# A change to a kernel

A Trainium2 kernel in raw Bass. Each change is traced through the code before it is run; then its result is given, and at the end why.

## The inputs

From the reference program:

~~~python
D_MODEL = 1024
BATCH = 1
SEQ = 512
DEPTH = 1
DEC_BATCH = 8
DEC_SEQ = 4
PAST_LEN = 2048
PAGE_SIZE = 128
HEAD_DIM = 64
POOL_WINDOWS = (2, 4, 8, 16)
POOL_GROUP = D_MODEL // 16
POOL_WIDTH = POOL_GROUP * len(POOL_WINDOWS)
POOL_BUF = max(POOL_WINDOWS) - 1
NSA_HEADS = D_MODEL // 128
NSA_KV_HEADS = 2
NSA_HPG = NSA_HEADS // NSA_KV_HEADS
NSA_WIDTH = NSA_HEADS * HEAD_DIM
KV_WIDTH = 2 * NSA_KV_HEADS * HEAD_DIM
CMP_BLOCK = 32
CMP_STRIDE = 16
SLC_BLOCK = 64
SLC_TOPK = 16
WINDOW = 512
SEL_Q_BLOCK = 32
WIN_Q_BLOCK = 128
MEM_TOKENS = 256
MEM_HEADS = 4
MEM_WIDTH = MEM_HEADS * HEAD_DIM
NUM_BUCKETS = 32
MAX_DISTANCE = 128
N_EXPERTS = 32
TOP_K = 4
D_FF = D_MODEL
SWIGLU_ALPHA = 1.702
SWIGLU_LIMIT = 7.0
MOE_BLOCK = 64
N_BRANCH = 3
EPS = 1e-6
IN_SPLITS = (POOL_WIDTH, NSA_WIDTH, MEM_WIDTH, KV_WIDTH, KV_WIDTH, KV_WIDTH, 3 * NSA_HEADS, N_BRANCH * D_MODEL)
D_IN = sum(IN_SPLITS)
SCALE = HEAD_DIM ** -0.5
kernel_name = "hybrid_pool_nsa_memxattn_moe_step"
~~~

The reference program's inputs, by name, type and shape:

~~~text
x_prompt: float32 [1, 512, 1024]
x_sample: float32 [8, 4, 1024]
cache_cmp_kv: float32 [1, 160, 128, 2, 2, 64]
cache_slc_kv: float32 [1, 160, 128, 2, 2, 64]
cache_win_kv: float32 [1, 8, 512, 2, 2, 64]
cache_mem_kv: float32 [1, 8, 256, 2, 4, 64]
state_pool: float32 [1, 8, 15, 256]
page_table: int32 [8, 16]
mem_prompt: float32 [1, 256, 1024]
rel_bias: float32 [32, 8]
norm1_g: float32 [1, 1024]
w_in: float32 [1, 1024, 4888]
nsa_qk_norm: float32 [1, 4, 64]
mem_qk_norm: float32 [1, 2, 64]
cmp_w: float32 [1, 2, 32, 64, 64]
cmp_pe: float32 [1, 2, 32, 64]
pool_w: float32 [1, 4, 64, 64]
pool_scale: float32 [1, 256]
mem_norm_g: float32 [1, 1024]
w_mem_kv: float32 [1, 1024, 512]
w_up_pool: float32 [1, 256, 1024]
w_up_nsa: float32 [1, 512, 1024]
w_up_mem: float32 [1, 256, 1024]
w_out: float32 [1, 1024, 1024]
norm2_g: float32 [1, 1024]
router_w: float32 [1, 1024, 32]
router_b: float32 [1, 32]
w_gu: float32 [1, 32, 1024, 2048]
b_gu: float32 [1, 32, 2048]
w_down: float32 [1, 32, 1024, 1024]
b_down: float32 [1, 32, 1024]
~~~

## The kernel

This version passes the check below. Parts that the changes do not touch are left out, as marked.

~~~python
import math
from contextlib import ExitStack
import numpy as np
import concourse.bass as bass
from concourse import mybir
F32 = mybir.dt.float32
BF16 = mybir.dt.bfloat16
I32 = mybir.dt.int32
U32 = mybir.dt.uint32
ALU = mybir.AluOpType
ACT = mybir.ActivationFunctionType
AX = mybir.AxisListType.X
# ... lines 13 to 17 left out
NT = 5
ROWS = [128, 128, 128, 128, 32]
KD = D // 128
# ... lines 21 to 36 left out
WTOK = 1560
# ... lines 38 to 55 left out
def shape_constants():
# ... lines 57 to 72 left out
    c["c_before"] = np.triu(np.ones((128, 128), np.float32), 1)
# ... lines 74 to 126 left out
def lay_out(a):
# ... lines 128 to 138 left out
    f["w_tok"] = np.concatenate([q, w[:, qm0:c0], w[:, s0:s0 + 128], w[:, w0:w0 + 128], w[:, c0:s0],
# ... lines 140 to 191 left out
def build_program(nc, i, o, stop_after=99):
    ctx = ExitStack()
    with ctx:
        of_phase = []
        def sem(name):
            of_phase.append(nc.alloc_semaphore(name=name))
            return of_phase[-1]
# ... lines 199 to 207 left out
        psum = ctx.enter_context(nc.psum_tensor("psum", [128, 8, 512], F32))
# ... lines 209 to 222 left out
        def bank(b, n=1):
            return psum[:, b] if n == 1 else psum[:, b:b + n]
        ident = take(128)
        ones = take(128)
# ... lines 227 to 231 left out
        sumsq, root, rinv = take(8), take(8), take(8)
# ... lines 233 to 238 left out
        hT = take(KD, NTOK)
        gates = take(NT, 24)
        oT_at = cursor[0]
        oT_nsa = take(4, NTOK)
        oT_mem = take(2, NTOK)
        oT_pool = take(2, NTOK)
        tail_base = cursor[0]
        qT = take(4, NTOK)
        qmT = take(2, NTOK)
        ksT = take(NTOK)
        kwT = take(NTOK)
        kmT = take(2, MEM)
        v_slc = take(NT, 128)
        v_win = take(NT, 128)
        zm = take(2, 512)
        kcT = take(NS + 1, 128)
        v_cmp = take(NS + 1, 128)
        phase_base = cursor[0]
        mT = take(KD, MEM)
        w_tok = take(KD, WTOK)
        w_mem = take(KD, 512)
        w_u_at = cursor[0]
        w_u = take(KD, 256)
        mem = take(2, D)
        xT = take(2, D)
        zt = arena[:, oT_at:oT_at + 2 * WTOK].rearrange("p (b n) -> p b n", b=2)
        zsq = take(D)
        gain_rows = take(1408)
        ss16, rt16, ri16 = take(16), take(16), take(16)
# ... lines 268 to 274 stand in the diff
        table = [arena[:, a:a + BIASL] for a in at_words]
        scr_desc = scratch("scr_desc", [8, 128 * BIASL])
        cursor[0] = phase_base
        page_row = take(NS * PAGES, dt=U32)
        after_pages = cursor[0]
        u_prompt = take(2, 16 + NP_TOK)
        u_sample = take(2, NS, 16 + TS)
        sum_a = take(2, 16 + NP_TOK)
        sum_b = take(2, 16 + NP_TOK)
        ssum_a = take(2, NS, 16 + TS)
        ssum_b = take(2, NS, 16 + TS)
        dT = take(2, NTOK)
        inv_count = take(2, NP_TOK)
        w_pool = take(2, 128)
        hist = take(256)
        u_rows = take(2, 256)
        u_new = take(2, NS * TS)
        early_base = cursor[0]
        gain_kc = take(128)
        w_cmp = take(2, 8, 128)
        pe_cmp = take(2, 8, 2)
        sub_rows = take(2, ROWF)
        early_end = cursor[0]
        assert early_end <= w_u_at
        s_cw = lasting("s_cw")
        s_pg = sem("s_pg")
        s_ix = sem("s_ix")
        page_list = sub_rows[:, 1, 0:NS * PAGES].bitcast(I32)
        s_sub = [lasting(f"s_sub{n}") for n in range(3)]
        s_subw = [lasting(f"s_subw{n}") for n in range(3)]
        s_const = sem("s_const")
        s_gain = sem("s_gain")
        s_rel, s_rp = sem("s_rel"), sem("s_rp")
# ... lines 308 to 313 stand in the diff
        s_pool = sem("s_pool")
        s_root = sem("s_root")
        s_gc = sem("s_gc")
        s_xT = [sem(f"s_xT{n}") for n in range(7)]
        s_xn = sem("s_xn")
        s_fix = sem("s_fix")
        s_tp = sem("s_tp")
        s_hT = sem("s_hT")
        s_zp = sem("s_zp")
        s_ze = sem("s_ze")
        s_sq = sem("s_sq")
        s_ss = sem("s_ss")
        s_rt = sem("s_rt")
        s_zn = sem("s_zn")
        s_vc = sem("s_vc")
        s_gn = sem("s_gn")
        s_zo = [sem(f"s_zo{n}") for n in range(2)]
        s_mo = sem("s_mo")
        s_tq = sem("s_tq")
        s_te = sem("s_te")
        s_cp = sem("s_cp")
        s_up = sem("s_up")
        s_ue = sem("s_ue")
        s_pl = sem("s_pl")
        s_uz = sem("s_uz")
        s_ht = sem("s_ht")
        s_he = sem("s_he")
        s_uo = sem("s_uo")
        s_dT = sem("s_dT")
# ... lines 343 to 354 left out
        rows_of = lambda n: ROWS[n] if n < NT else 128
        src = lambda n: x[0:rows_of(n), n, :] if n < NT else mem[:, n - NT, :]
        dstT = lambda n: hT[:, :, 128 * n:128 * n + rows_of(n)] if n < NT else mT[:, :, 128 * (n - NT):128 * (n - NT) + 128]
# ... lines 358 to 374 left out
        def bf16_parts(link, pool, parts, rest, part_f32):
            for part in range(3):
                q = slice(32 * part, 32 * part + 32)
# ... lines 378 to 386 left out
        SP_PAGES, ACT_PAGES, POOL_PAGES = range(0, 7), range(7, 10), range(10, PAGES)
        def load_page(eng, dst, table, s, pg, sem):
            at = PAGES * s + pg
            first = eng.value_load(page_row[0:1, at:at + 1], min_val=0, max_val=n_rows - 128)
            eng.dma_start(dst, i[table][bass.ds(first, 128)]).then_inc(sem, 16)
        def gather_page(pool, dst, table, s, pg, sem):
            at = PAGES * s + pg
            pool.indirect_dma_start(dst, None, i[table], bass.IndirectOffsetOnAxis(page_row[:, at:at + 1], 0)).then_inc(sem, 16)
        def load_sub(eng, s, pgs):
            for pg in pgs:
                load_page(eng, page_of(sub_buf(s), pg), "cache_cmp", s, pg, s_sub[s % 3])
        def gather_sub(pool, s):
            for pg in POOL_PAGES:
                gather_page(pool, page_of(sub_buf(s), pg), "cache_cmp", s, pg, s_subw[s % 3])
        with nc.Block() as block:
            @block.sync
            def _(sp):
                def load_x(n):
                    r = rows_of(n)
                    from_ = i["x_all"][128 * n:128 * n + r] if n < NT else i["mem"][128 * (n - NT):128 * (n - NT) + 128]
                    sp.dma_start(src(n), from_).then_inc(s_x[n], 16)
                def load_turned(n):
                    r = rows_of(n)
                    if n >= 2:
                        sp.wait_ge(s_hT, n - 1)
                    sp.dma_start(xT[:, n % 2, 0:KD * r], i["x_turned"][n, :, 0:KD * r]).then_inc(s_xT[n], 16)
                w = i["w_tok"].rearrange("(k p) n -> p k n", p=128)
                def load_w_tok(c):
                    a, b = CH[c]
# ... lines 416 to 422 stand in the diff
                load_x(1)
                load_turned(1)
                load_w_tok(1)
                for part in range(3):
                    sp.dma_start(rel_rest[32 * part:32 * part + 32], i["rel_bias"]).then_inc(s_rel, 16)
                for c in range(2, 4):
                    load_w_tok(c)
                sp.dma_start(gain_rows, i["gain_rows"].partition_broadcast(128).rearrange("p a n -> p (a n)")
                             ).then_inc(s_gain, 16)
                for n in range(2, 7):
                    load_x(n)
                for n in range(2, 4):
                    load_turned(n)
                sp.dma_start(w_mem, i["w_mem"].rearrange("(k p) n -> p k n", p=128)).then_inc(s_wmem, 16)
                sp.dma_start(w_u, i["w_u"].rearrange("(k p) n -> p k n", p=128)).then_inc(s_wmem, 16)
                sp.dma_start(desc_b[0:97].bitcast(I32), i["c_dist_desc"]).then_inc(s_oh, 16)
                sp.dma_start(asc_b[0:97].bitcast(I32), i["c_dist_asc"]).then_inc(s_oh, 16)
                sp.dma_start(out_ws[:, 0:508], i["cache_win"][:, 4:512]).then_inc(s_cp, 16)
                sp.dma_start(out_ps[:, 0:11], i["state_pool"][:, 4:15]).then_inc(s_cp, 16)
                load_turned(4)
                for n in range(NT):
                    r = ROWS[n]
                    z = zt[0:r, n % 2]
                    sp.wait_ge(s_zn, n + 1)
                    sp.wait_ge(s_ze, 4 * n + 4)
                    if n < 4:
                        oc, os_, ow = tok_rows(out_cp, n), tok_rows(out_sp, n), tok_rows(out_wp, n)
                        sp.dma_start(ow[:, 0:128], z[:, 896:1024]).then_inc(s_zo[n % 2], 16)
                        sp.dma_start(ow[:, 128:256], z[:, 1408:1536]).then_inc(s_zo[n % 2], 16)
# ... lines 452 to 462 left out
                sp.dma_start(out_mp.rearrange("(m p) c -> p m c", p=128), zm).then_inc(s_mo, 16)
                sp.wait_ge(s_zp, 22)
                sp.dma_start(page_list, i["page_list"].partition_broadcast(128).rearrange("p a n -> p (a n)")).then_inc(s_pg, 16)
                sp.dma_start(inv_count, i["c_inv_count"].rearrange("p (k t) -> p k t", k=2)).then_inc(s_pl, 16)
                sp.dma_start(w_pool, i["w_pool"].rearrange("k p n -> p k n")).then_inc(s_pl, 16)
                sp.dma_start(hist[0:120], i["state_pool"].rearrange("s t c -> (s t) c")).then_inc(s_pl, 16)
                sp.dma_start(w_cmp, i["w_cmp"].rearrange("p (c j m) -> p c j m", c=2, j=8)).then_inc(s_cw, 16)
                sp.dma_start(pe_cmp, i["pe_cmp"].rearrange("p (c j r) -> p c j r", c=2, j=8)).then_inc(s_cw, 16)
                sp.dma_start(gain_kc, i["gain_rows"][:, 1280:1408].partition_broadcast(128)
                             .rearrange("p a n -> p (a n)")).then_inc(s_cw, 16)
                sp.wait_ge(s_ix, 1)
                load_sub(sp, 0, range(0, 10))
                for h in range(NH):
                    if h in BY_DVE:
                        sp.wait_ge(s_td, BY_DVE.index(h) + 1)
                    else:
                        sp.wait_ge(s_ta, by_act(h))
                    sp.dma_start(scr_desc[h].rearrange("(p m) -> p m", p=128), table[h]).then_inc(s_tw, 16)
                    load_sub(sp, 1, range(h + h // 3, h + 1 + (h + 1) // 3) if h < 7 else range(9, 10))
                sp.wait_ge(s_he, 4)
                sp.dma_start(out_pp, u_rows[0:15, 0]).then_inc(s_uo, 16)
                sp.dma_start(out_ps[:, 11:15], u_rows[0:32, 1]).then_inc(s_uo, 16)
                sp.wait_ge(s_zo[0], 16 * 15)
                sp.wait_ge(s_zo[1], 16 * 10)
                sp.wait_ge(s_mo, 16)
                sp.wait_ge(s_cp, 32)
                sp.wait_ge(s_uo, 32)
                sp.wait_ge(s_tw, 16 * NH)
            @block.scalar
# ... lines 492 to 498 stand in the diff
                    act.activation(root[0:r, n:n + 1], sumsq[0:r, n:n + 1], ACT.Sqrt, bias=eps[0:r],
                                   scale=1.0 / D).then_inc(s_root, 1)
                def evacuate(n):
                    r = ROWS[n]
                    if n >= 2:
                        act.wait_ge(s_zo[n % 2], 80 * (n // 2))
                        act.wait_ge(s_tq, 2 * n - 2)
                        act.wait_ge(s_vc, n - 1)
                    if n == NT - 1:
                        act.wait_ge(s_zp, 4 * n + 3)
                        for j in range(4):
                            ins = act.activation(zt[0:r, n % 2, 384 * j:384 * j + 384], bank(2)[32 * j:32 * j + 32, 0:384], ACT.Copy)
                            if j:
                                ins.then_inc(s_ze, 1)
                    for c, (a, b) in enumerate(CH):
                        if n == NT - 1 and c < 3:
                            continue
                        act.wait_ge(s_zp, 4 * n + c + 1)
                        if n == 0:
                            act.wait_ge(s_xn, 1)
                            act.activation(zt[0:r, 0, a:b], bank(2 + c)[0:r, 0:b - a], ACT.Copy, scale=rinv[0:r, 0:1]).then_inc(s_ze, 1)
                        else:
                            act.activation(zt[0:r, n % 2, a:b], bank(2 + c)[0:r, 0:b - a], ACT.Copy).then_inc(s_ze, 1)
                def evacuate_mem(m):
                    act.wait_ge(s_zp, 21 + m)
                    act.activation(zm[:, m], bank(2 + m), ACT.Copy).then_inc(s_ze, 1)
                def roots(n):
                    r = rows_of(n)
                    act.wait_ge(s_ss, n + 1)
                    act.activation(rt16[0:r], ss16[0:r], ACT.Sqrt, bias=eps[0:r], scale=1.0 / HD).then_inc(s_rt, 1)
                def heads_out(n):
                    r = ROWS[n]
                    t = slice(128 * n, 128 * n + r)
                    act.wait_ge(s_tq, 2 * n + 1)
                    act.activation(qT[:, :, t], bank(6)[:, 0:4 * r].rearrange("p (a b) -> p a b", a=4), ACT.Copy,
                                   scale=QSCALE).then_inc(s_te, 1)
                    act.wait_ge(s_tq, 2 * n + 2)
                    b7 = bank(7)[:, 0:4 * r].rearrange("p (a b) -> p a b", a=4)
                    act.activation(qmT[:, :, t], b7[:, 0:2], ACT.Copy, scale=QSCALE).then_inc(s_te, 1)
                    act.activation(ksT[:, t], b7[:, 2], ACT.Copy).then_inc(s_te, 1)
                    act.activation(kwT[:, t], b7[:, 3], ACT.Copy).then_inc(s_te, 1)
                def keys_out(m):
# ... lines 541 to 548 stand in the diff
                    if n >= 2:
                        heads_out(n - 2)
                for m in range(2):
                    evacuate_mem(m)
                    roots(NT + m)
                    heads_out(NT - 2 + m)
                for m in range(2):
                    keys_out(m)
                def table_out(h):
                    act.wait_ge(s_tb, h + 1)
                    act.activation(table[h], table_psum(h), ACT.Copy).then_inc(s_ta, 1)
                act.wait_ge(s_uz, 1)
                for k in range(2):
                    act.wait_ge(s_up, 2 * k + 1)
                    act.activation(u_prompt[:, k, 16:16 + HALF], bank(2 + 2 * k)[:, 0:HALF], ACT.Copy).then_inc(s_ue, 1)
                    if k == 0:
                        act.wait_ge(s_bc, 1)
                        act.activation(bias_cmp_p.rearrange("p h m -> p m h"),
                                       bank(0)[:, 0:8 * SHIFTS].rearrange("p (m h) -> p m h", h=8), ACT.Copy).then_inc(s_bce, 1)
                    act.wait_ge(s_up, 2 * k + 2)
                    b = bank(3 + 2 * k)
                    act.activation(u_prompt[:, k, 16 + HALF:], b[:, 0:NP_TOK - HALF], ACT.Copy).then_inc(s_ue, 1)
                    act.activation(u_sample[:, k, :, 16:], b[:, NP_TOK - HALF:HALF].rearrange("p (s t) -> p s t", t=TS),
                                   ACT.Copy).then_inc(s_ue, 1)
                    act.activation(u_new[:, k], b[:, NP_TOK - HALF:HALF], ACT.Copy).then_inc(s_ue, 1)
                    for h in (1, 3, 4) if k == 0 else (5, 6, 7):
                        table_out(h)
                for k in range(2):
                    act.wait_ge(s_ht, k + 1)
                    act.activation(u_sample[:, k, :, 1:16], bank(6 + k)[:, 0:120].rearrange("p (s t) -> p s t", t=15),
                                   ACT.Copy).then_inc(s_he, 1)
                act.wait_ge(s_ht, 3)
                act.activation(u_rows[0:15, 0], bank(0)[0:15, 0:256], ACT.Copy).then_inc(s_he, 1)
                act.wait_ge(s_ht, 4)
                act.activation(u_rows[0:32, 1], bank(1)[0:32, 0:256], ACT.Copy).then_inc(s_he, 1)
                for h in range(2):
                    for k in range(2):
                        act.wait_ge(s_pp, 2 * h + k + 1)
                        act.activation(oT_pool[:, k, h * HALF:(h + 1) * HALF], bank(2 + 2 * k + h)[:, 0:HALF], ACT.Copy,
                                       scale=psc[:, k:k + 1]).then_inc(s_po, 1)
            @block.vector
            def _(dve):
                link = linked(dve, s_dve, [0])
                dve.memset(ones, 1.0).then_inc(s_ones, 1)
                dve.memset(eps, EPS).then_inc(s_ones, 1)
                dve.memset(rel_parts[96:97], NEG).then_inc(s_r97, 1)
                def norm(n):
# ... lines 596 to 606 stand in the diff
                    dve.tensor_tensor(dstT(n), xT[:, n % 2].rearrange("p (k t) -> p k t", k=KD),
                                      g1c.unsqueeze(2).to_broadcast([128, KD, 128]), ALU.mult).then_inc(s_hT, 1)
# ... lines 609 to 626 stand in the diff
                    heads = 16 if n < NT else 4
                    z = zt[0:r, n % 2, 0:D] if n < NT else zm[:, n - NT, 0:256]
                    g = gain_rows[0:r, 0:D] if n < NT else gain_rows[0:r, D:D + 256]
                    zh = z.rearrange("p (h d) -> p h d", d=HD)
                    dve.wait_ge(s_sq, n + 1)
                    dve.tensor_reduce(ss16[0:r, 0:heads], zsq[0:r, 0:heads * HD].rearrange("p (h d) -> p h d", d=HD),
                                      AX, ALU.add).then_inc(s_ss, 1)
                    dve.wait_ge(s_rt, n + 1)
                    link(dve.reciprocal(ri16[0:r, 0:heads], rt16[0:r, 0:heads]))
# ... lines 636 to 654 stand in the diff
                dve.wait_ge(s_zp, 22)
                dve.memset(u_prompt[:, :, 0:16], 0.0).then_inc(s_uz, 1)
                dve.wait_ge(s_rp, 12)
                dve.wait_ge(s_r97, 1)
                dve.tensor_copy(rel97[0:97], rel_parts[0:97].unsqueeze(2).to_broadcast([97, 8, 128])).then_inc(s_r97, 1)
                dve.wait_ge(s_pg, 16)
                dve.tensor_scalar(page_row, page_list, float(PAGE), cols[:, 0:1], ALU.mult, ALU.add).then_inc(s_ix, 1)
                for h in BY_DVE:
                    dve.wait_ge(s_tb, h + 1)
                    dve.tensor_copy(table[h], table_psum(h)).then_inc(s_td, 1)
                dve.wait_ge(s_pl, 48)
                dve.wait_ge(s_uz, 1)
                us, sa, sb_ = u_sample, ssum_a, ssum_b
                W = 16 + NP_TOK
                WS = 16 + TS
                for k in range(2):
                    u, a, b = u_prompt[:, k], sum_a[:, k], sum_b[:, k]
                    dve.wait_ge(s_ue, 4 * k + 4)
                    link(dve.tensor_tensor(a[:, 1:W], u[:, 1:W], u[:, 0:W - 1], ALU.add))
                    link(dve.tensor_tensor(b[:, 3:W], a[:, 3:W], a[:, 1:W - 2], ALU.add))
                    if k:
                        link(dve.tensor_tensor(a[:, 7:W], b[:, 7:W], b[:, 3:W - 4], ALU.add))
                        link(dve.tensor_tensor(b[:, 15:W], a[:, 15:W], a[:, 7:W - 8], ALU.add))
                    link(dve.tensor_copy(a[64:128, 16:W], b[64:128, 16:W]))
                    link(dve.tensor_tensor(a[:, 16:W], a[:, 16:W], inv_count[:, k], ALU.mult))
                    dve.tensor_tensor(dT[:, k, 0:NP_TOK], a[:, 16:W], u[:, 16:W], ALU.subtract).then_inc(s_dT, 1)
                dve.wait_ge(s_he, 2)
                for k in range(2):
                    x_, y_, z_ = us[:, k], sa[:, k], sb_[:, k]
# ... lines 684 to 691 left out
                    for h in range(2):
                        q = slice(64 * h, 64 * h + 64)
                        link(dve.tensor_scalar(z_[q, :, 16:WS], y_[q, :, 16:WS], 1.0 / (2, 4, 8, 16)[2 * k + h], None, ALU.mult))
                    dve.tensor_tensor(dT[:, k, NP_TOK:].rearrange("p (s t) -> p s t", t=TS), z_[:, :, 16:WS],
                                      x_[:, :, 16:WS], ALU.subtract).then_inc(s_dT, 1)
            @block.gpsimd
            def _(pool):
                pool.wait_ge(s_rel, 48)
                bf16_parts(linked(pool, s_rp, [0]), pool, rel_parts, rel_rest, rel_part)
                for n in range(NT + 2):
                    r = rows_of(n)
                    if n:
                        pool.wait_ge(s_ss, n)
                    if n == 0:
                        pool.wait_ge(s_root, 7)
                    if n < NT:
                        pool.wait_ge(s_ze, 4 * n + 2)
                        z = zt[0:r, n % 2, 0:D]
                        pool.tensor_tensor(zsq[0:r], z, z, ALU.mult).then_inc(s_sq, 1)
                        pool.wait_ge(s_ze, 4 * n + 3)
                        pool.tensor_copy(v_slc[0:r, n], zt[0:r, n % 2, 1280:1408])
                        pool.tensor_copy(v_win[0:r, n], zt[0:r, n % 2, 1408:1536]).then_inc(s_vc, 1)
                    else:
                        pool.wait_ge(s_ze, 16 + n)
                        z = zm[:, n - NT, 0:256]
                        pool.tensor_tensor(zsq[:, 0:256], z, z, ALU.mult).then_inc(s_sq, 1)
                pool.wait_ge(s_zp, 22)
                pool.wait_ge(s_ix, 1)
                for s in range(2):
                    gather_sub(pool, s)
            @block.tensor
            def _(pe):
# ... lines 724 to 734 stand in the diff
                    if n == NT - 1:
                        pe.wait_ge(s_ze, 4 * n - 3)
                        for k in range(KD):
                            for j in range(4):
# ... lines 739 to 745 stand in the diff
                            mm = pe.matmul(bank(5)[0:r, 0:b - a], dstT(n)[:, k], w_tok[:, k, a:b], start=(k == 0), stop=(k == KD - 1))
                        mm.then_inc(s_zp, 1)
# ... lines 748 to 764 stand in the diff
                        pe.wait_ge(s_ze, 19)
# ... lines 766 to 773 stand in the diff
                        r = ROWS[n]
                        z = zt[0:r, n % 2]
                        if n:
                            pe.wait_ge(s_te, 4 * n - 3)
                        for p in range(4):
                            mm = pe.transpose(bank(6)[:, p * r:(p + 1) * r], z[:, p * 128:p * 128 + 128], ident[0:r, 0:r])
                        mm.then_inc(s_tq, 1)
                        if n:
                            pe.wait_ge(s_te, 4 * n)
                        for p in range(4):
                            mm = pe.transpose(bank(7)[:, p * r:(p + 1) * r], z[:, 512 + p * 128:640 + p * 128],
                                              ident[0:r, 0:r])
                        mm.then_inc(s_tq, 1)
                    else:
                        pe.wait_ge(s_te, 20 + n - NT)
                        for p in range(2):
                            mm = pe.transpose(bank(7)[:, p * 128:(p + 1) * 128], zm[:, n - NT, p * 128:p * 128 + 128], ident)
                        mm.then_inc(s_tq, 1)
                for n in range(1, 7):
                    project(n - 1)
                    if n >= 3:
                        heads(n - 3)
                project(6)
                for n in range(4, 7):
                    heads(n)
                def bias_table(h):
                    if h == 1:
                        pe.wait_ge(s_bce, 1)
                    elif h >= 2 and h - 2 in BY_DVE:
# ... lines 803 to 806 left out
                    pe.matmul(bank(b0), rel97[0:97, h], desc_b[0:97, 0:512], start=True, stop=True)
                    pe.matmul(bank(b1)[:, 0:BIASL - 512], rel97[0:97, h], desc_b[0:97, 512:], start=True, stop=True
# ... lines 809 to 830 left out
                for k in range(2):
                    pe.transpose(bank(6 + k)[:, 0:120], hist[0:120, k * 128:k * 128 + 128], ident[0:120, 0:120]
                                 ).then_inc(s_ht, 1)
                pe.wait_ge(s_ue, 8)
                for k in range(2):
                    mm = pe.transpose(bank(0)[0:15, k * 128:k * 128 + 128], u_prompt[:, k, 16 + NP_TOK - 15:], ident)
                mm.then_inc(s_ht, 1)
                for k in range(2):
                    mm = pe.transpose(bank(1)[0:32, k * 128:k * 128 + 128], u_new[:, k], ident)
# ... lines 840 to 956 left out
        with nc.Block() as block:
# ... lines 958 to 995 left out
            def _(act):
# ... lines 997 to 1002 left out
                for r in range(2):
                    q = slice(64 * r, 64 * r + 64)
# ... lines 1005 to 1021 left out
                def blocks_in(s, c):
# ... lines 1023 to 1027 left out
                    for r in range(2):
                        q = slice(64 * r, 64 * r + 64)
# ... lines 1030 to 1068 left out
            def _(dve):
                link = linked(dve, s_d2, [0])
                dve.tensor_tensor(both_halves, ident[:, 0:64], ident[:, 64:128], ALU.add).then_inc(s_bh, 1)
                dve.wait_ge(s_cw, 48)
                cp = dve.tensor_copy
                def after(s):
# ... lines 1075 to 1082 left out
                    link(dve.tensor_tensor(heads(kn[0:n]), heads(bank(6)[0:n, 0:128]),
                                           kc_ri[0:n].unsqueeze(2).to_broadcast([n, 2, HD]), ALU.mult))
# ... lines 1085 to 1094 left out
            def _(pe):
# ... lines 1096 to 1102 left out
                def tokens(c):
# ... lines 1104 to 1108 left out
                    for q in range(4):
                        if c:
                            pe.wait_ge(s_kv[q], 1)
                        for jj in range(2):
                            for g in range(2):
                                at = 2 * jj + g
                                mm = pe.transpose(bank(q)[:, at * n:(at + 1) * n], rows[:, c, 2 * q + jj, g], ident[0:n, 0:n])
# ... lines 1116 to 1145 left out
                def keys(s):
# ... lines 1147 to 1152 left out
                    pe.transpose(bank(7)[:, 0:n], kn[0:n], ident[0:n, 0:n]).then_inc(s_kt, 1)
# ... lines 1154 to 1181 left out
        C, M, S, W_ = range(4)
# ... lines 1183 to 1211 left out
        with nc.Block() as block:
# ... lines 1213 to 1233 left out
            def _(pool):
                blocks_of = lambda ap: ap.rearrange("p (j k) -> p j k", j=32)
                def mask_blocks(r):
                    pool.wait_ge(d_pk, r + 1)
                    pool.tensor_tensor(blocks_of(scores[:, 0:PAST]), blocks_of(bias_slc),
                                       pick[:, r, 3, 0:32].unsqueeze(2).to_broadcast([128, 32, 64]),
# ... lines 1240 to 1255 left out
            def _(act):
# ... lines 1257 to 1282 left out
                def heads_out(r):
                    filled(act, 6, "o", r)
                    for g in range(2):
                        q = slice(64 * g, 64 * g + 64)
# ... lines 1287 to 1290 left out
                def memory_out(r):
                    b = bank_of("om", r)
                    filled(act, b, "om", r)
                    for mp in range(2):
                        for m2 in range(2):
                            q = slice(64 * m2, 64 * m2 + 64)
# ... lines 1297 to 1317 left out
            def _(dve):
# ... lines 1319 to 1321 left out
                for t in range(TS):
                    q = slice(32 * t, 32 * t + 32)
                    dst = rel_rows[q].rearrange("b (s h t) -> b t s h", s=4, t=TS)[:, t]
                    dve.tensor_copy(dst, rel4[q].unsqueeze(1).to_broadcast([32, 4, 8])).then_inc(s_rr, 1)
                link(dve.memset(q_rows, 0.0))
                link(dve.memset(qm_rows, 0.0))
                for g in range(2):
                    q = slice(64 * g, 64 * g + 64)
# ... lines 1330 to 1332 left out
                for mp in range(2):
                    for m2 in range(2):
                        q = slice(64 * m2, 64 * m2 + 64)
# ... lines 1336 to 1341 left out
                dve.tensor_tensor(bias_new, mask_new, bank(6)[:, 0:32].unsqueeze(1).to_broadcast([128, 2, 32]),
# ... lines 1343 to 1360 left out
                def importance(r):
# ... lines 1362 to 1367 left out
                    dve.tensor_copy(p_exp[0:NCMP_S, r].rearrange("n (s p q) -> n s p q", s=4, p=4),
                                    p_s.unsqueeze(2).to_broadcast([NCMP_S, 4, 4, 8])).then_inc(d_px, 1)
# ... lines 1370 to 1477 left out
            def _(pe):
                rows_of_seq = [slice(32 * s, 32 * s + 32) for s in range(4)]
# ... lines 1480 to 1528 left out
                def turn_compressed(r):
                    pe.wait_ge(d_pn, r + 1)
                    to_fill(pe, 4 + r, "c", r)
                    pe.transpose(bank(4 + r)[0:NCMP_S, 0:128], p_cmp[:, r, 0:NCMP_S], ident).then_inc(full[4 + r], 1)
# ... lines 1533 to 1542 left out
                def turn_memory(r):
# ... lines 1544 to 1546 left out
                    for a in range(2):
                        mm = pe.transpose(bank(6)[:, 128 * a:128 * a + 128], sc_m[:, 128 * a:128 * a + 128], ident)
# ... lines 1549 to 1558 left out
                def turn_selected(r):
                    pe.wait_ge(d_ex, exp_no(S, r))
                    for q in range(4):
                        to_fill(pe, 4 + q, "p", r, q)
                        for a in range(4):
                            at = 128 * (4 * q + a)
                            mm = pe.transpose(bank(4 + q)[:, 128 * a:128 * a + 128], scores[:, at:at + 128], ident)
                        mm.then_inc(full[4 + q], 1)
                    to_fill(pe, 1, "pn", r)
                    pe.transpose(bank(1)[0:32, 0:128], scores[:, PAST:], ident).then_inc(full[1], 1)
# ... lines 1569 to 1582 left out
                def turn_window(r):
                    pe.wait_ge(d_ex, exp_no(W_, r))
                    to_fill(pe, 4, "w", r)
                    for a in range(4):
                        mm = pe.transpose(bank(4)[:, 128 * a:128 * a + 128], sc_w[:, 128 * a:128 * a + 128], ident)
                    mm.then_inc(full[4], 1)
                    to_fill(pe, 0, "wn", r)
                    pe.transpose(bank(0)[0:32, 0:128], new_sc[:, r, 1], ident).then_inc(full[0], 1)
# ... lines 1591 to 1601 left out
                def turn_rows(r):
                    emptied(pe, 2 + r, "sv", r)
                    to_fill(pe, 6, "o", r)
                    pe.transpose(bank(6)[:, 0:128], o_rows[:, r], ident).then_inc(full[6], 1)
                def turn_memory_rows(r):
# ... lines 1607 to 1609 left out
                    for mp in range(2):
                        mm = pe.transpose(bank(b)[:, 128 * mp:128 * mp + 128], om_rows[:, r, 128 * mp:128 * mp + 128], ident)
# ... lines 1612 to 1699 left out
        with nc.Block() as block:
# ... lines 1701 to 1713 left out
            def _(pool):
                for i_q, (n, p) in enumerate(q_steps):
# ... lines 1716 to 1718 left out
                    if kind == MEMB:
                        pool.tensor_tensor(mem_probs(n), mem_probs(n), c[:, 0:4].unsqueeze(2).to_broadcast([128, 4, MEM]),
                                           ALU.mult).then_inc(a_pr, 1)
                    elif kind == CMP:
                        pool.tensor_tensor(compact(n), compact(n), c.rearrange("q (g p) -> q g p", g=2).unsqueeze(3)
                                           .to_broadcast([128, 2, 4, NCMP_P]), ALU.mult).then_inc(a_pr, 1)
# ... lines 1725 to 1777 left out
            def _(dve):
# ... lines 1779 to 1786 left out
                def scores_of(i_q, g):
# ... lines 1788 to 1798 left out
                    elif kind == CMP and g == 0:
# ... lines 1800 to 1810 left out
                        dve.tensor_tensor(sc, sc, best4.unsqueeze(3).to_broadcast([128, 2, 4, NCMP_P]),
# ... lines 1812 to 1851 left out
            def _(pe):
                def queries(i_q):
# ... lines 1854 to 1856 left out
                    tok = slice(128 * t, 128 * t + 128)
# ... lines 1858 to 1862 left out
                    halves = [slice(64 * g, 64 * g + 64) for g in range(2)]
# ... lines 1864 to 1882 left out
                def turn(j):
# ... lines 1884 to 1886 left out
                    for g in range(2):
                        if j:
                            pe.wait_ge((a_ta, a_td)[g], j)
                        for k in range(4):
# ... lines 1891 to 1897 left out
                            mm = pe.transpose(bank(4 + g)[0:rows, 128 * k:128 * k + 128], src, ident)
# ... lines 1899 to 1960 left out
        before = take(128)
# ... lines 1962 to 2038 left out
        with nc.Block() as block:
            @block.sync
            def _(sp):
# ... lines 2042 to 2058 left out
                sp.dma_start(ring[0], weights(slice(0, 1), 0)).then_inc(e_in[0], 16)
                for n in range(NT):
                    if n == NT - 2:
                        sp.wait_ge(x_p, 2 * NT)
                        sp.wait_ge(g_mx, 24)
                        sp.dma_start(ring[1], weights(slice(0, 1), 1)).then_inc(e_in[1], 16)
# ... lines 2065 to 2069 left out
            def _(pool):
# ... lines 2071 to 2078 left out
                link(pool.tensor_tensor(hot_gate.rearrange("p n k e -> p (n k) e"), hot.rearrange("p n k e -> p (n k) e"),
                                        g4.rearrange("p n k -> p (n k)").unsqueeze(2).to_broadcast([128, NT * TOPK, NE]),
# ... lines 2081 to 2106 left out
            def _(dve):
# ... lines 2108 to 2135 left out
                def norm2(n):
                    r = ROWS[n]
                    dve.wait_ge(x_rt, n + 1)
                    link(dve.reciprocal(rinv[0:r, n:n + 1], root[0:r, n:n + 1]))
# ... lines 2140 to 2143 left out
                    dve.scalar_tensor_tensor(x2n[0:r, n % 2], x[0:r, n], rinv[0:r, n:n + 1], g2_row[0:r], ALU.mult, ALU.mult
                                             ).then_inc(x_n, 1)
                def to_hT2(n):
# ... lines 2147 to 2149 left out
                    for h in range(2):
                        dve.wait_ge(x_tp, 2 * n + h + 1)
                        dve.tensor_tensor(hT2[:, n % 2, 4 * h:4 * h + 4, 0:r],
                                          bank(4 + h)[:, 0:4 * r].rearrange("p (a b) -> p a b", a=4),
                                          g2c[:, 4 * h:4 * h + 4].unsqueeze(2).to_broadcast([128, 4, r]), ALU.mult
# ... lines 2155 to 2161 left out
                def logits_in(n):
                    r = ROWS[n]
                    dve.wait_ge(x_lg, n + 1)
                    dve.scalar_tensor_tensor(logit[0:r, n], bank(6)[0:r, 0:NE], rinv[0:r, n:n + 1], router_b[0:r], ALU.mult, ALU.add
# ... lines 2166 to 2193 left out
                dve.tensor_tensor(eg, best[:, :, 0:TOPK], best[:, :, 0:1].to_broadcast([128, NT, TOPK]), ALU.subtract
# ... lines 2195 to 2199 left out
                link(dve.tensor_tensor(flat3(hot), iota32.unsqueeze(1).to_broadcast([128, NT * TOPK, NE]),
                                       flat(best_f).unsqueeze(2).to_broadcast([128, NT * TOPK, NE]), ALU.is_equal))
# ... lines 2202 to 2205 left out
                link(dve.tensor_tensor(g4, eg, eg_sum.unsqueeze(2).to_broadcast([128, NT, TOPK]), ALU.mult))
# ... lines 2207 to 2211 left out
                link(dve.tensor_tensor_scan(ends, ones[:, 0:NE], nblk, 0.0, ALU.mult, ALU.add))
# ... lines 2213 to 2217 left out
                dve.tensor_copy(ebw[0:NBLK + 1], eb[0:NBLK + 1, 0:1].to_broadcast([NBLK + 1, 128])).then_inc(r_eb, 1)
                dve.tensor_copy(n_used[:, 0:1], ends[:, NE - 1:NE])
                dve.wait_ge(r_rank, 1)
                link(dve.tensor_tensor(comb, bank(5)[:, 0:NT * NE].rearrange("p (n e) -> p n e", n=NT),
                                       base_.unsqueeze(1).to_broadcast([128, NT, NE]), ALU.add))
                for n in range(NT):
                    ins = dve.tensor_tensor(hot_any[:, n], hot[:, n], comb[:, n].unsqueeze(1).to_broadcast([128, TOPK, NE]),
# ... lines 2225 to 2237 left out
                for n in range(NT):
# ... lines 2239 to 2241 left out
                    wide = lambda ap, w: ap.unsqueeze(2).to_broadcast([r, TOPK, w])
                    link(dve.tensor_tensor(hot_blk[0:r, s, :, 1], iota128[0:r, 0:NBLK + 1].unsqueeze(1).to_broadcast([r, TOPK, NBLK + 1]),
                                           wide(blk_f[0:r, n], NBLK + 1), ALU.is_equal))
                    dve.tensor_tensor(hot_slot[0:r, s], iota128[0:r, 0:SLOTS].unsqueeze(1).to_broadcast([r, TOPK, SLOTS]),
# ... lines 2246 to 2264 left out
            def _(pe):
                pe.wait_ge(s_hT_again, 16)
                for u in range(24):
# ... lines 2268 to 2271 left out
                    halves = [slice(h * HALF, (h + 1) * HALF) for h in range(2)]
# ... lines 2273 to 2305 left out
                def turn_x(n):
                    r = ROWS[n]
                    for h in range(2):
# ... lines 2309 to 2311 left out
                        for k in range(4):
                            mm = pe.transpose(bank(4 + h)[:, k * r:(k + 1) * r], x[0:r, n, (4 * h + k) * 128:(4 * h + k + 1) * 128],
                                              ident[0:r, 0:r])
# ... lines 2315 to 2350 left out
                pe.matmul(bank(6)[:, 64:65 + NBLK], ebw[0:NBLK + 1], ident[0:NBLK + 1, 0:NBLK + 1], start=True, stop=True
                          ).then_inc(r_ebp, 1)
                pe.wait_ge(r_gm, 3)
                for n in range(NT):
                    r = ROWS[n]
                    out = bank(2)[0:32, 128 * n:128 * n + r] if n < 4 else bank(3)[0:32, 0:r]
                    mm = pe.transpose(out, gmat[0:r, n], ident[0:r, 0:r])
# ... lines 2358 to 2435 left out
        with nc.Block() as block:
            @block.sync
            def _(sp):
                sp.dma_start(ring[2], weights(slice(0, 1), 2)).then_inc(e_in[2], 16)
# ... lines 2440 to 2481 left out
            def _(pool):
                def gather(b):
                    pool.tensor_copy(row_from[:, 0:G].unsqueeze(1), slot_from[:, bass.ds(b, 1)]).then_inc(e_ix, 1)
# ... lines 2485 to 2494 left out
                with pool.Fori(0, NBLK // 9) as nine:
                    with pool.If(9 * nine < blocks):
                        with pool.Fori(0, 9) as one:
                            b = 9 * nine + one
                            with pool.If(b < blocks):
                                pool.wait_ge(e_xT, b + 1)
                                gather(b + 1)
                                pool.tensor_copy(cur_gate[:, 0:G].unsqueeze(1), slot_gate[:, bass.ds(b, 1)]).then_inc(e_ir, 1)
                                pool.tensor_copy(row_to[:, 0:G].unsqueeze(1), slot_row[:, bass.ds(b, 1)]).then_inc(e_ir, 1)
# ... lines 2504 to 2546 left out
            def _(dve):
# ... lines 2548 to 2550 left out
                def to_bias_of(b):
                    dve.tensor_copy(bias_of[0:96], e_match[0:96, bass.ds(b, 1)].to_broadcast([96, 32])).then_inc(e_bs, 1)
# ... lines 2553 to 2601 left out
                for h in range(2):
                    half = slice(512 * h, 512 * h + 512)
                    dve.wait_ge(y_half[h], 16)
                    for k in range(TOPK):
                        ins = dve.tensor_tensor(x_end(ORDER[-1])[:, half], x_end(ORDER[-1])[:, half], four(ORDER[-1])[:, k, half], ALU.add)
# ... lines 2607 to 2697 left out
~~~

## The check

Each version is built for the chip and then run in the instruction-level simulator with its race detector on. The run must end, and the outputs must be finite and agree with the reference within bounds. A version can fail by a data race, a semaphore race, a deadlock, NaN or inf, wrong values, a read of memory that it has not written, or a refusal by the build. The simulator fills memory that was never written with NaN and refuses most reads of bytes that still belong to an earlier tile.

## Change 1, to the kernel above

~~~diff
--- before.py
+++ after.py
@@ -268,7 +268,8 @@
         desc_b = take(BIASL // 2, dt=I32).bitcast(BF16)
         asc_b = take(CMPL // 2, dt=I32).bitcast(BF16)
         rel97 = take(8, 128, dt=BF16)
-        diag = rel97.rearrange("p a b -> p (a b)").bitcast(F32).rearrange("p (s n) -> p s n", s=4)[:, 0:2]
+        diag = rel97.rearrange("p a b -> p (a b)").bitcast(F32).rearrange("p (s n) -> p s n", s=4)
+        root_bank = lambda n: bank(1 if n in (2, 3) else 0)[:, 128 * (n % 4):128 * (n % 4) + rows_of(n)]
         assert cursor[0] <= 53000 - 8 * SHIFTS
         mem_at, zsq_at, gain_at = 44454, 48550, 49574
         at_words = [mem_at + BIASL * h for h in range(6)] + [zsq_at + 256, gain_at]
@@ -308,6 +309,7 @@
         s_ones = sem("s_ones")
         s_x = [sem(f"s_x{n}") for n in range(7)]
         s_wtok = [sem(f"s_wtok{c}") for c in range(4)]
+        s_wt0 = sem("s_wt0")
         s_wmem = sem("s_wmem")
         s_act = sem("s_act")
         s_dve = sem("s_dve")
@@ -416,7 +418,9 @@
                     sp.dma_start(w_tok[:, :, a:b], w[:, :, a:b]).then_inc(s_wtok[c], 16)
                 sp.dma_start(gain_cols, i["gain_cols"]).then_inc(s_gc, 16)
                 load_turned(0)
-                load_w_tok(0)
+                for half in range(2):
+                    q = slice(4 * half, 4 * half + 4)
+                    sp.dma_start(w_tok[:, q, 0:512], w[:, q, 0:512]).then_inc(s_wtok[0] if half else s_wt0, 16)
                 load_x(0)
                 for dst, name in ((ident, "c_ident"), (cols[:, 0:5], "c_cols"), (iota32, "c_iota32")):
                     sp.dma_start(dst, i[name]).then_inc(s_const, 16)
@@ -492,7 +496,7 @@
             def _(act):
                 link = linked(act, s_act, [0])
                 act.wait_ge(s_ones, 2)
-                for n in range(7):
+                def mean_square(n):
                     r = rows_of(n)
                     act.wait_ge(s_x[n], 16)
                     link(act.activation(zsq[0:r], src(n), ACT.Square, accum_out=sumsq[0:r, n:n + 1]))
@@ -541,8 +545,13 @@
                     act.wait_ge(s_tq, 11 + m)
                     act.activation(kmT[:, :, 128 * m:128 * m + 128],
                                    bank(7)[:, 0:256].rearrange("p (a b) -> p a b", a=2), ACT.Copy).then_inc(s_te, 1)
+                for n in range(4):
+                    mean_square(n)
                 for n in range(NT):
                     evacuate(n)
+                    if n == 0:
+                        for m in range(4, 7):
+                            mean_square(m)
                     roots(n)
                     act.wait_ge(s_ze, 4 * n + 4)
                     act.activation(gates[0:ROWS[n], n], zt[0:ROWS[n], n % 2, 1536:WTOK], ACT.Sigmoid).then_inc(s_gn, 1)
@@ -596,11 +605,11 @@
                     r = rows_of(n)
                     dve.wait_ge(s_root, n + 1)
                     link(dve.reciprocal(rinv[0:r, n:n + 1], root[0:r, n:n + 1]))
-                    if n >= 2:
-                        dve.wait_ge(s_tp, n - 1)
+                    if n >= 4:
+                        dve.wait_ge(s_tp, n - 3)
                     if n == 0:
                         dve.wait_ge(s_const, 48)
-                    dve.tensor_scalar(diag[0:r, n % 2, 0:r], ident[0:r, 0:r], rinv[0:r, n:n + 1], None, ALU.mult).then_inc(s_xn, 1)
+                    dve.tensor_scalar(diag[0:r, n % 4, 0:r], ident[0:r, 0:r], rinv[0:r, n:n + 1], None, ALU.mult).then_inc(s_xn, 1)
                 def gained(n):
                     dve.wait_ge(s_xT[n], 16)
                     dve.wait_ge(s_gc, 16)
@@ -609,18 +618,16 @@
                 def rooted(n):
                     dve.wait_ge(s_zp, 4)
                     dve.wait_ge(s_tp, n + 1)
-                    dve.tensor_tensor(dstT(n), dstT(n), bank(n % 2)[:, 0:128].unsqueeze(1).to_broadcast([128, KD, 128]),
+                    dve.tensor_tensor(dstT(n), dstT(n), root_bank(n).unsqueeze(1).to_broadcast([128, KD, 128]),
                                       ALU.mult).then_inc(s_fix, 1)
                 def to_hT(n):
                     r = rows_of(n)
                     g = g1c if n < NT else gmc
-                    dve.wait_ge(s_tp, n + 1)
+                    dve.wait_ge(s_tp, (2, 2, 4, 4, 7, 7, 7)[n])
                     dve.wait_ge(s_xT[n], 16)
-                    if n == 2:
-                        dve.wait_ge(s_fix, 1)
                     for k in range(KD):
                         ins = dve.scalar_tensor_tensor(dstT(n)[:, k], xT[:, n % 2, r * k:r * k + r], g[:, k:k + 1],
-                                                       bank(n % 2)[:, 0:r], ALU.mult, ALU.mult)
+                                                       root_bank(n), ALU.mult, ALU.mult)
                     ins.then_inc(s_hT, 1)
                 def head_norm(n):
                     r = rows_of(n)
@@ -636,19 +643,19 @@
                     link(dve.tensor_tensor(zh, zh, ri16[0:r, 0:heads].unsqueeze(2).to_broadcast([r, heads, HD]), ALU.mult))
                     dve.tensor_tensor(z, z, g, ALU.mult).then_inc(s_zn, 1)
                 gained(0)
-                norm(0)
-                norm(1)
+                for n in range(2):
+                    norm(n)
                 to_hT(1)
-                for n in range(2, 7):
-                    if n == 2:
-                        rooted(0)
+                for n in range(2, 4):
                     norm(n)
-                    if n >= 3:
-                        to_hT(n - 1)
+                rooted(0)
+                for n in range(4, 7):
+                    norm(n)
+                for n in range(3, 7):
+                    to_hT(n - 1)
                     if n == 3:
                         dve.wait_ge(s_gain, 16)
-                    if n >= 3:
-                        head_norm(n - 3)
+                    head_norm(n - 3)
                 to_hT(6)
                 for n in range(4, 7):
                     head_norm(n)
@@ -724,11 +731,10 @@
                 def spread_root(n):
                     r = rows_of(n)
                     pe.wait_ge(s_xn, n + 1)
-                    if n >= 2:
-                        pe.wait_ge(s_hT, n - 1)
-                    if n == 2:
+                    if n == 4:
                         pe.wait_ge(s_fix, 1)
-                    pe.matmul(bank(n % 2)[:, 0:r], ones[0:r], diag[0:r, n % 2, 0:r], start=True, stop=True).then_inc(s_tp, 1)
+                        pe.wait_ge(s_hT, 2)
+                    pe.matmul(root_bank(n), ones[0:r], diag[0:r, n % 4, 0:r], start=True, stop=True).then_inc(s_tp, 1)
                 def project(n):
                     r = rows_of(n)
                     pe.wait_ge(s_hT, n + 1)
@@ -739,7 +745,6 @@
                                 mm = pe.matmul(bank(2)[32 * j:32 * j + 32, 0:384], dstT(n)[:, k], w_tok[:, k, 384 * j:384 * j + 384],
                                                start=(k == 0), stop=(k == KD - 1), tile_position=(0, 32 * j))
                         mm.then_inc(s_zp, 3)
-                        spread_root(n + 1)
                         pe.wait_ge(s_ze, 4 * n)
                         a, b = CH[3]
                         for k in range(KD):
@@ -748,17 +753,17 @@
                     elif n < NT:
                         for c, (a, b) in enumerate(CH):
                             if n == 0:
-                                pe.wait_ge(s_wtok[c], 16)
+                                pe.wait_ge(s_wtok[c] if c else s_wt0, 16)
                             if n:
                                 pe.wait_ge(s_ze, 4 * n - 3 + c)
                             for k in range(KD):
+                                if n == c == 0 and k == KD // 2:
+                                    pe.wait_ge(s_wtok[0], 16)
                                 mm = pe.matmul(bank(2 + c)[0:r, 0:b - a], dstT(n)[:, k], w_tok[:, k, a:b],
                                                start=(k == 0), stop=(k == KD - 1))
                             mm.then_inc(s_zp, 1)
-                            if n == c == 0:
-                                spread_root(0)
-                            if c == 0:
-                                spread_root(n + 1)
+                            for m in {(0, 0): (0, 1), (1, 0): (2, 3), (1, 3): (4, 5, 6)}.get((n, c), ()):
+                                spread_root(m)
                     else:
                         if n == NT:
                             pe.wait_ge(s_wmem, 32)
@@ -766,8 +771,6 @@
                         for k in range(KD):
                             mm = pe.matmul(bank(2 + n - NT), dstT(n)[:, k], w_mem[:, k], start=(k == 0), stop=(k == KD - 1))
                         mm.then_inc(s_zp, 1)
-                        if n == NT:
-                            spread_root(n + 1)
                 def heads(n):
                     pe.wait_ge(s_zn, n + 1)
                     if n < NT:
~~~

### Trace

1. Hunks in order.
 - H1: `diag` takes all four 128-column slices of `rel97`; new `root_bank(n)`: bank 1 for n = 2, 3, otherwise bank 0, at columns 128*(n%4).
 - H2: new semaphore `s_wt0`.
 - H3: `w_tok[:, :, 0:512]` is loaded as two k-halves, on `s_wt0` and then `s_wtok[0]`.
 - H4/H5: the ACT loop becomes `mean_square(n)`, run for 0..3 before `evacuate(0)` and for 4..6 after it.
 - H6: `norm` waits `s_tp >= n-3` for n >= 4 and writes slot n%4.
 - H7: `rooted` and `to_hT` read `root_bank`; `to_hT`'s `s_tp` wait comes from a table; DVE's `s_fix` wait is gone.
 - H8: DVE order is reworked.
 - H9..H12: `spread_root` waits are changed, and its calls move into projects 0 and 1.

2. Names and views. `root_bank` calls `rows_of`, which is assigned later in the same function. The lambda is only called inside the block, after that assignment. Its columns are n=0: 0:128, n=1: 128:256, n=2: 256:384, n=3: 384:512, n=4: 0:32, n=5: 128:256, n=6: 256:384. All lie inside one 512-column bank. `rel97` holds 8*128 bf16, which is 512 fp32 or four slices of 128, so slots 2 and 3 exist without new space.

3. Does anything else use slots 2 and 3 early? The printed writer of `rel97` is DVE's `tensor_copy(rel97[0:97], ...)`, after `dve.wait_ge(s_zp, 22)`. Every spread matmul precedes project(6)'s increment on PE, where matmuls complete in program order, so the diag reads are over by then.

4. Split weight load. Is CH[0] (0, 512)? The CH line is left out. Pool squares `zt[..., 0:D]` after `s_ze >= 4n+2`, so two chunks reach column 1024. Each fits a 512-column bank, which forces (0,512) and (512,1024). Half 0 loads k 0..3 on `s_wt0`; half 1 loads k 4..7 on `s_wtok[0]`. PE waits `s_wt0` 16 before k=0 and `s_wtok[0]` 16 at `k == KD // 2` = 4. Each semaphore carries one DMA, so the full 16 means landed data. Later projects run behind both waits.

5. DVE slots. norm(0..3) write fresh slots 0..3. norm(4) reuses slot 0 and waits `s_tp >= 1`, when spread 0 has read it; norm(5) waits 2, norm(6) waits 3. PE increments `s_tp` in the order 0..6, so each count names the right reader. The spread waits `s_xn >= n+1`, and norms are issued in order 0..6.

6. PSUM bank 0, first use. PE issues spread 0 and 1 after project(0) chunk 0. `to_hT(1)` waits `s_tp >= 2`, so both writes have landed before DVE reads bank 0. `rooted(0)` waits `s_zp >= 4`, beyond spread 1 in PE order. Could PE write bank 0 during these reads? Its next bank-0 write is spread 4, which waits `s_fix >= 1` and `s_hT >= 2`. The count `s_hT` is 1 from `gained(0)` and 2 from `to_hT(1)`, so the second read is covered exactly.

7. Bank 1. Spread 2 and 3 write after project(1) chunk 0. `to_hT(2)` and `to_hT(3)` both wait `s_tp >= 4`, so no PE write to bank 1 is pending. A wait of 3 for `to_hT(2)` would have collided with spread 3; the table gives 4. Bank 0, second use: spreads 4, 5, 6, read by `to_hT(4..6)` after `s_tp >= 7`. The next printed PE work in banks 0/1 comes after project(6), which needs `s_hT >= 7`, past all these reads.

8. Several `start=True` groups share a bank. The Trainium skill's PSUM page says starting clears written-bits, not data. Each spread is a single matmul with nothing accumulated later, so earlier columns survive.

9. The removed DVE wait on `s_fix`. With or without it, `s_hT >= 3` implies that hT block 0 is finished, since `rooted(0)` comes before `to_hT(2)` on DVE. Who still orders readers of that block? PE waits `s_fix` itself at spread 4, before its later hT use. Anyone seeing `s_hT >= 5` gets it through `to_hT(4)`, which waits `s_tp >= 7`, after PE's `s_fix` wait. `rooted(0)` overwriting block 0 against project(0)'s reads is held by `s_zp >= 4`.

10. Deadlock, first trips. ACT: squares 0..3 need only `s_x`; SP issues those loads with no wait except load_turned's, and load_x(2), (3) come before load_turned(2). DVE: gained(0), norm(0), norm(1), then `to_hT(1)` needs tp 2. PE: project(0) chunk 0 needs `s_hT` 1, then spreads 0 and 1 need `s_xn` 1 and 2, then chunks 1..3 reach zp 4. ACT evacuate(0) needs zp 1..4 and xn 1, giving ze 4, then squares 4..6 give `s_root` 7.

11. Middle trip. PE project(1) needs hT 2 and ze 1..4; spreads 2 and 3 need xn 3, 4, from norm(2), norm(3) with roots 3, 4 already made. After zp 8, spreads 4..6 need fix 1 and xn 5..7. DVE reaches these through rooted(0) (zp 4) and norm(4..6), with roots 5..7 and tp 1..3. No edge returns to PE beyond spread 3. Then DVE does `to_hT(2)` and head_norm(0). Pool's first square waits `s_root` 7, met; its `s_sq` lets `s_ss` 1 through, ACT roots(0) gives rt 1, then ACT enters evacuate(1) with zp 5..8 available. PE project(2) needs hT 3 and ze 5: both come.

12. Last trips. DVE runs `to_hT(3)`, hn(1), `to_hT(4)`, hn(2), `to_hT(5)`, hn(3), `to_hT(6)`, hn(4..6): the same interleave as before, minus norms. project(4) and project(5) lose their spreads, which were issued long before. `s_tp` totals 7 either way. The `.get((n, c), ())` map fires (0,1), (2,3), (4,5,6), each n once. SP lines 452 to 462, which would hold load_turned(5) and (6), are left out; their relation to `s_hT` and `s_zn` is not altered by the DVE order.

13. Scratch `zsq` on ACT now overlaps time with evacuations. Pool's first write to it waits `s_root >= 7`, and each root follows the linked Square on ACT, so all ACT writes are done. `evacuate(0)` reads `rinv` column 0 after `s_xn` 1; norm(1..6) write other columns. ACT's `link` counter follows issue order, since `mean_square` is emitted where it is called.

14. xT slots. load_turned(2) waits `s_hT` 1 and load_turned(3) waits 2, after gained(0) and `to_hT(1)` respectively; `rooted` does not read xT.

15. Weighing. No fault follows from the printed lines. The riskiest new access is spread 4 writing bank 0, which `rooted(0)` and `to_hT(1)` read; `pe.wait_ge(s_fix, 1)` with `pe.wait_ge(s_hT, 2)` closes it. The forecast is a pass.

Verdict before the run: it passes the check (chance of passing: 91 in 100).

### Result

The version passed the check. It also gave the right result on a Trainium2 chip.

## Why change 1 passed

A near version failed with a data race:

~~~text
PsumBankConflict: PSUM bank conflict (core 0): DVE READ(psum) and the earlier PE WRITE(psum) both use PSUM bank 0, partitions 0-31, and nothing orders them: the earlier instruction is PE instruction #44 and engine DVE is only synchronized with PE instructions through #34.
Prior Instruction I-1012 :  PE Matmult wait:S[s_xn]>=4 out=[dt.float32@psum_set+384:[[4096, 128], [1, 128]]] in=[dt.float32@arena_set+52246:[[53000, 128], [1, 128]], dt.float32@arena_set+128:[[53000, 128], [1, 128]]] start_tensor_calc=True stop_tensor_calc=True tile_size=(128, 128) tile_position=(0, 0)  update:S[s_tp]++1
[cut]
~~~

From that version to this one:

~~~diff
--- before.py
+++ after.py
@@ -270,5 +270,5 @@
         rel97 = take(8, 128, dt=BF16)
         diag = rel97.rearrange("p a b -> p (a b)").bitcast(F32).rearrange("p (s n) -> p s n", s=4)
-        root_bank = lambda n: bank(n // 4)[:, 128 * (n % 4):128 * (n % 4) + rows_of(n)]
+        root_bank = lambda n: bank(1 if n in (2, 3) else 0)[:, 128 * (n % 4):128 * (n % 4) + rows_of(n)]
         assert cursor[0] <= 53000 - 8 * SHIFTS
         mem_at, zsq_at, gain_at = 44454, 48550, 49574
@@ -624,5 +624,5 @@
                     r = rows_of(n)
                     g = g1c if n < NT else gmc
-                    dve.wait_ge(s_tp, n + 1)
+                    dve.wait_ge(s_tp, (2, 2, 4, 4, 7, 7, 7)[n])
                     dve.wait_ge(s_xT[n], 16)
                     for k in range(KD):
@@ -650,10 +650,8 @@
                     norm(n)
                 rooted(0)
-                for n in range(4, 6):
+                for n in range(4, 7):
                     norm(n)
                 for n in range(3, 7):
                     to_hT(n - 1)
-                    if n == 3:
-                        norm(6)
                     if n == 3:
                         dve.wait_ge(s_gain, 16)
@@ -734,4 +732,7 @@
                     r = rows_of(n)
                     pe.wait_ge(s_xn, n + 1)
+                    if n == 4:
+                        pe.wait_ge(s_fix, 1)
+                        pe.wait_ge(s_hT, 2)
                     pe.matmul(root_bank(n), ones[0:r], diag[0:r, n % 4, 0:r], start=True, stop=True).then_inc(s_tp, 1)
                 def project(n):
@@ -762,5 +763,5 @@
                                                start=(k == 0), stop=(k == KD - 1))
                             mm.then_inc(s_zp, 1)
-                            for m in {(0, 0): (0, 1), (1, 0): (2, 3), (1, 2): (4, 5), (2, 0): (6,)}.get((n, c), ()):
+                            for m in {(0, 0): (0, 1), (1, 0): (2, 3), (1, 3): (4, 5, 6)}.get((n, c), ()):
                                 spread_root(m)
                     else:
~~~

The riskiest place is a PE spread writing a PSUM bank while DVE still reads another root there. Different columns do not help: the PSUM page of the Trainium skill makes bank × quadrant the unit of collision, and the message names bank 0, partitions 0-31.

The near version used `bank(n // 4)`, so spreads 0 to 3 shared bank 0. The message's write, with `S[s_xn]>=4` and `psum_set+384`, is spread 3. Counting matmuls only, project(0) with spreads 0 and 1 ends at #34. Eight more for project(1) chunk 0 and spread 2 make spread 3 #44. DVE synchronized through #34 fits `dve.wait_ge(s_zp, 4)`, so the reader is likely `rooted(0)`. It follows norm(3), whose increment releases spread 3.

Here `bank(1 if n in (2, 3) else 0)` moves spreads 2 and 3 to bank 1. Bank 0 is next written by spread 4, behind `pe.wait_ge(s_fix, 1)` and `pe.wait_ge(s_hT, 2)`, which cover `rooted(0)` and `to_hT(1)`. The table `(2, 2, 4, 4, 7, 7, 7)` makes each `to_hT` wait for the last spread of its group; `rooted(0)` does not use it and is past spread 1 by `dve.wait_ge(s_zp, 4)`. Dropping those waits or that table alone is not run.

The trace in hindsight. The forecast was right. Steps 6 and 7 decided it: the next bank-0 write is spread 4, held by both waits, and `to_hT(2)` waits for 4, not 3. Step 6 never says that spreads 2 and 3 would meet `rooted(0)` in bank 0; the bank split recorded in step 1 removes that pair.

Step 10 is false in "squares 0..3 need only `s_x`": ACT first passes `act.wait_ge(s_ones, 2)`. DVE's two opening memsets supply it, so no cycle follows.

Step 4 infers CH from other lines, step 7 speaks only of printed PE work after project(6), and step 12 leaves the omitted SP lines open. The pass settles these doubts for the checker; the correct chip run adds that the result holds there.

To carry over. When single-matmul results are packed as column slices of shared PSUM banks and issued earlier, list every PE write to each bank against every DVE read of that bank, whatever the columns. Check that the reader waits for the group's last write and that the next group's first write waits for the last reader.
